# A change to a kernel

A Trainium2 kernel in Tile. Each change is traced through the code before it is run; then its result is given, and at the end why.

## The inputs

From the reference program:

~~~python
D_MODEL = 1024
BATCH = 1
SEQ = 256
DEPTH = 1
HEAD_DIM = 64
BRANCH_W = D_MODEL // 4
N_BRANCH = 4
N_HEADS = BRANCH_W // HEAD_DIM
SC_K = 3
SB_BLOCK = 128
SSM_GROUPS = 2
SSM_STATE = 64
SSM_CONV_K = 4
SSM_CHUNK = 256
SSM_CONV_DIM = BRANCH_W + 2 * SSM_GROUPS * SSM_STATE
MOBA_BLOCK = 256
MOBA_TOPK = 3
MOBA_QCHUNK = 128
SEQ_MULTIPLE = 256
FFN_HIDDEN = ((8 * D_MODEL + 3 * 256 - 1) // (3 * 256)) * 256
RMS_EPS = 1e-6
W_A_IN = 3 * BRANCH_W
W_B_IN = 3 * BRANCH_W
W_C_IN = BRANCH_W + SSM_CONV_DIM + N_HEADS
W_D_IN = 3 * BRANCH_W
W_G_IN = N_BRANCH * D_MODEL
IN_SPLITS = [W_A_IN, W_A_IN + W_B_IN, W_A_IN + W_B_IN + W_C_IN,
             W_A_IN + W_B_IN + W_C_IN + W_D_IN]
N_IN = W_A_IN + W_B_IN + W_C_IN + W_D_IN + W_G_IN
DEPTH_2 = 2
N_MIXERS = 2
RET_HEADS = 4
RET_QK_DIM = D_MODEL // RET_HEADS
RET_V_DIM = 2 * RET_QK_DIM
RET_QK_WIDTH = RET_HEADS * RET_QK_DIM
RET_V_WIDTH = RET_HEADS * RET_V_DIM
RET_IN_WIDTH = 2 * RET_QK_WIDTH + 2 * RET_V_WIDTH
def setup_inputs(seed=0):
    out = dict(first_inputs(seed))
    for name, value in second_inputs(seed + 1).items():
        if name != "x":
            out[name + "_2"] = value
    return out
def setup_inputs(seed=0):
    import zlib
    import numpy as np
    out = dict(_drawn_inputs(seed))
    spreads = {}
    factors = {}
    for name, (base, spread) in spreads.items():
        noise = np.random.default_rng([zlib.crc32(name.encode()), seed]).standard_normal(out[name].shape)
        drawn = base * np.exp(spread * noise) if base else spread * noise
        out[name] = __import__('jax').numpy.asarray(drawn.astype(out[name].dtype))
    for name, factor in factors.items():
        out[name] = (out[name] * factor).astype(out[name].dtype)
    return out
~~~

## The kernel

This version passes the check below. Parts that the changes do not touch are left out, as marked.

~~~python
from contextlib import ExitStack
import numpy as np
import concourse.bass as bass
import concourse.tile as tile
from concourse import mybir
from concourse._compat import with_exitstack
# ... lines 7 to 12 stand in the diff
P = 128
D = 1024
S = 256
KD = 8
FF = 2816
NFF = FF // P
E = 8
FE = 3584
NFE = FE // P
# ... lines 22 to 27 stand in the diff
C_SNG = 56
C_CA = 58
C_SCW = 64
C_SCB = 80
C_SD = 84
C_GN = 86
C_DTB = 102
C_ALOG = 106
C_RDL = 110
C_SMALL = 118
NCOL = 118 + 8 * 4 + 8 * 8
O_ID = 0
O_TLT = 128
O_IOTA = 256
O_BEF = 384
O_IO8 = 512
O_MD = 520
O_MS = 904
O_TLE = 1288
O_TGE = 1544
NCST = 1672
H_F2 = 2 * 134 + 1
@with_exitstack
def kernel_body(
    ctx: ExitStack,
    tc: tile.TileContext,
    xT_d: bass.AP,
    ws_d: bass.AP,
    cols_d: bass.AP,
    cst_d: bass.AP,
    rot_d: bass.AP,
    fnorm_d: bass.AP,
    out: bass.AP,
):
# ... lines 62 to 68 left out
    const = ctx.enter_context(tc.tile_pool(name="const", bufs=1))
    rawp = ctx.enter_context(tc.tile_pool(name="rawp", bufs=NRAW))
    wp = ctx.enter_context(tc.tile_pool(name="wp", bufs=1))
# ... lines 72 to 80 left out
    psp = ctx.enter_context(tc.tile_pool(name="psp", bufs=2, space=bass.MemoryType.PSUM))
    ctx.enter_context(tc.manual_schedule(engines={mybir.EngineType.PE, mybir.EngineType.SP}))
# ... lines 83 to 85 left out
    def fetch(pool):
        if nf[0] < NU:
            t = pool if isinstance(pool, bass.AP) else pool.tile([P, UN], F32, tag="raw", name="raw")
            edges = {0: (0, HQ, HU, UN), NU - 1: (0, HU, UN)}.get(nf[0], (0, UN))
            for a, b in zip(edges, edges[1:]):
# ... lines 91 to 94 left out
            raw.append((t, pool))
            nf[0] += 1
        elif isinstance(pool, bass.AP):
            nc.sync.dma_start(pool[:, 0:D], fnorm_d)
    def more_room(name, n):
        pool = ctx.enter_context(tc.tile_pool(name=name, bufs=n))
        for _ in range(n):
            fetch(pool)
    half_ = [0, 0]
    def split(scales=None, between=None):
        if not raw or (half_[1] == H_F2 and scales is None):
# ... lines 106 to 109 left out
        if scales is None:
            for o in (slice(0, HQ), slice(HQ, HU)) if half_[1] == 1 else (slice(0, HU),):
                nc.scalar.activation(out=wh[:, o], in_=r[:, o], func=AF.Copy)
                nc.vector.tensor_tensor(out=wl[:, o], in0=r[:, o], in1=wh[:, o].bitcast(F32), op=ALU.subtract)
                if between is not None and o.start == 0:
                    between()
        else:
            for t in range(2):
                o = slice(t * 512, t * 512 + 512)
                nc.scalar.activation(out=wh[:, o], in_=r[:, o], func=AF.Copy, scale=scales[:, t:t + 1])
                nc.vector.scalar_tensor_tensor(out=wl[:, o], in0=r[:, o], scalar=scales[:, t:t + 1],
                                               in1=wh[:, o].bitcast(F32), op0=ALU.mult, op1=ALU.subtract)
        wq.append((wh, wl))
        if half_[0]:
            fetch(raw.pop(0)[1])
        half_[0] ^= 1
    side = []
    def beside(gen, wait=1):
        side.append([wait, gen])
    def advance(item):
        try:
            item[0] = next(item[1]) or 1
        except StopIteration:
            side.remove(item)
    def advance_new(gen):
        item = [0, gen]
        side.append(item)
# ... lines 137 to 141 left out
    def chain(*gens):
        for g in gens:
            yield from g()
    def half(ahead=True):
# ... lines 146 to 151 left out
        return wq.pop(0)
    def bank(tag="mm", shape=(P, 2, S)):
        return psp.tile(list(shape), F32, tag=tag, name=tag, bufs={"mm": 4, "sd": 2, "dn": 2}[tag])
    mm = nc.tensor.matmul
    def mm3T(ps, u, b, xh, xl, start, stop):
# ... lines 157 to 159 left out
        mm(ps, wh[:, c], xl, start=False, stop=False)
        mm(ps, wl[:, c], xh, start=False, stop=stop)
    def unitT(xh, xl):
        ps = bank()
        for cb in range(2):
            u = half()
            for k in range(KD):
                mm3T(ps[:, cb], u, k, xh[:, k], xl[:, k], k == 0, k == KD - 1)
        return ps
    def unit_late(xh, xl, late=2):
        ps = [bank("mm", (P, S)) for _ in range(2)]
        us = []
        for cb in range(2):
            us.append(half(ahead=not cb))
            for k in range(KD - late):
                mm3T(ps[cb], us[cb], k, xh[:, k], xl[:, k], k == 0, False)
        for cb in range(2):
            for k in range(KD - late, KD):
                mm3T(ps[cb], us[cb], k, xh[:, k], xl[:, k], False, k == KD - 1)
        split()
        return ps
    def stripX(xh, xl, mid=None):
        pss = [bank("mm", (P, 512)) for _ in range(2)]
        for h in range(4):
            wh, wl = half()
            for t in range(2):
                ts_ = slice(t * P, (t + 1) * P)
                for kk in range(2):
# ... lines 188 to 190 left out
                    mm(pss[t], xl[:, k, ts_], wh[:, c], start=False, stop=False)
                    mm(pss[t], xh[:, k, ts_], wl[:, c], start=False, stop=k == KD - 1)
            if h == 1 and mid is not None:
                mid()
        return pss
    def bc2(ap):
        return ap.unsqueeze(1).to_broadcast([P, 2, S])
# ... lines 198 to 200 left out
    sm = ctx.enter_context(tc.tile_pool(name="sm", bufs=2))
    pt = ExitStack()
    TMP = pt.enter_context(tc.tile_pool(name="TMP", bufs=2, side="right"))
    pd1 = ExitStack()
    D1 = pd1.enter_context(tc.tile_pool(name="D1", bufs=1))
    pa = ExitStack()
    A = pa.enter_context(tc.tile_pool(name="A", bufs=1))
    pm = ExitStack()
    M = pm.enter_context(tc.tile_pool(name="M", bufs=1))
    cstA = M.tile([P, NCST - O_MD], F32, name="cstA")
    nc.sync.dma_start(cols, cols_d)
    for _ in range(2):
# ... lines 213 to 215 left out
    for _ in range(NRAW - 2):
        fetch(rawp)
    ident = cst[:, O_ID:O_ID + P]
    tlt = cst[:, O_TLT:O_TLT + P]
    iota1 = cst[:, O_IOTA:O_IOTA + P]
    io8 = cst[:, O_IO8:O_IO8 + 8]
    before = cst[:, O_BEF:O_BEF + 2 * E * E].rearrange("p (a e f) -> p a e f", a=2, e=E)
    mdiag, mstrict, tle, tge = (cstA[:, o - O_MD:o - O_MD + n] for o, n in
                                ((O_MD, 384), (O_MS, 384), (O_TLE, 256), (O_TGE, P)))
    ones = const.tile([P, P], F32, name="ones")
    nc.vector.memset(ones, 1.0)
# ... lines 227 to 231 left out
    xl = const.tile([P, KD, S], F32R, name="xl")
# ... lines 233 to 235 left out
    rcol = const.tile([P, 2], F32, name="rcol")
# ... lines 237 to 239 left out
    def rsqrt(dst, var, n, scale=None, eng=None):
        if scale is not None:
            v = sm.tile([P, n], F32, tag=f"rs_{n}", name="rs")
            (eng or nc.vector).tensor_scalar(out=v, in0=var, scalar1=scale, scalar2=EPS, op0=ALU.mult, op1=ALU.add)
            var = v
        nc.gpsimd.tensor_tensor(out=dst, in0=var, in1=mhalf[:, 0:n], op=ALU.pow)
    def log1p_exp(x, n):
        e, u, l, d, m = (sm.tile([P, n], F32, tag=f"sp{i}_{n}", name=f"sp{i}", bufs=1) for i in range(5))
        nc.scalar.activation(out=e, in_=x, func=AF.Abs)
        nc.scalar.activation(out=e, in_=e, func=AF.Exp, scale=-1.0)
# ... lines 250 to 252 left out
        nc.vector.tensor_scalar(out=m, in0=d, scalar1=0.0, scalar2=None, op0=ALU.is_equal)
# ... lines 254 to 259 left out
    def colsum(ssum):
        ps = bank("sd", (P, 2, 2))
        for t in range(2):
            mm(ps[:, t], ssum[:, t * P:(t + 1) * P], ones[:, 0:2], start=True, stop=True)
        return ps[:, :, 0]
    def rms_col(dst, ssum):
        rsqrt(dst, colsum(ssum), 2, 1.0 / D)
    def diag(srcs):
        dgs = [TMP.tile([P, P], F32, tag="dg", name="dg", bufs=4) for _ in srcs]
        for dg, c in zip(dgs, srcs):
            nc.vector.tensor_scalar(out=dg, in0=ident, scalar1=c, scalar2=None, op0=ALU.mult)
        return dgs
    def to_row(dgs):
        ps = bank("sd", (P, len(dgs) * P))
        for i, dg in enumerate(dgs):
            mm(ps[:, i * P:(i + 1) * P], ones, dg, start=True, stop=True)
# ... lines 276 to 278 left out
    def resplit(c, n, gcol, ssum=None, first=False):
        for j in range(c, c + n):
            g = gcol[:, j:j + 1]
            nc.scalar.activation(out=xh[:, j], in_=xT[:, j], func=AF.Copy, scale=g)
            nc.vector.scalar_tensor_tensor(out=xl[:, j], in0=xT[:, j], scalar=g, in1=xh[:, j].bitcast(F32),
                                           op0=ALU.mult, op1=ALU.subtract)
        if ssum is not None:
            sumsq(c, n, ssum, first)
    def sumsq(c, n, ssum, first, scale=None):
        for j in range(c, c + n):
            kw = {} if scale is None else {"scale": scale[:, j:j + 1]}
# ... lines 290 to 297 left out
    start.enter_context(tc.manual_schedule(engines={mybir.EngineType.Activation, mybir.EngineType.DVE}))
# ... lines 299 to 301 left out
    for _ in range(WB - 2):
        split()
    def first_sumsq():
        for c in range(0, KD, 2):
            sumsq(c, 2, ss, c == 0)
            yield 1
    with pa:
# ... lines 309 to 311 left out
        def evT(ps, name, out_ap=None):
            t = M.tile([P, 2, S], F32, name=name) if out_ap is None else out_ap
            nc.vector.tensor_tensor(out=t, in0=ps, in1=bc2(rrow), op=ALU.mult)
            return t
        def hilo(dst, j, src):
            h, l = dst
            nc.scalar.activation(out=h[:, j], in_=src, func=AF.Copy)
            nc.vector.tensor_tensor(out=l[:, j], in0=src, in1=h[:, j].bitcast(F32), op=ALU.subtract)
# ... lines 320 to 325 left out
        nc.gpsimd.tensor_tensor(out=wdt, in0=col(C_SMALL, 32).rearrange("p (k c) -> p k c", c=4),
                                in1=col(C_N1, 8).unsqueeze(2).to_broadcast([P, KD, 4]), op=ALU.mult)
# ... lines 328 to 332 left out
        def moba(j, qT, kT, vb):
            s = [bank("sd", (P, 2, S)) for _ in range(2)]
# ... lines 335 to 347 left out
            for t, c in T01:
                nc.vector.tensor_reduce(out=mx[:, :, t], in_=p[:, :, c], axis=AX.X, op=ALU.max)
# ... lines 350 to 353 left out
            for t, c in T01:
                nc.vector.tensor_reduce(out=l[:, :, t], in_=p[:, :, c], axis=AX.X, op=ALU.add)
# ... lines 356 to 566 left out
        def branch(c, gt):
            u = half()
            tt = []
            for ip in range(2):
# ... lines 571 to 577 left out
                tt.append(t)
# ... lines 579 to 585 left out
        for c in range(4, KD, 2):
            gg = []
            for _ in range(2):
                g = B.tile([P, 4, S], F32, tag="gate2", name="gate2")
                for h in range(2):
                    ps = unitT(xh, xl)
                    nc.vector.tensor_tensor(out=g[:, 2 * h:2 * h + 2], in0=ps, in1=bc2(rrow), op=ALU.mult)
                    nc.scalar.activation(out=g[:, 2 * h:2 * h + 2], in_=g[:, 2 * h:2 * h + 2], func=AF.Sigmoid)
                gg.append(g)
# ... lines 595 to 607 left out
    def ffn(after):
        with ExitStack() as pf:
            H = pf.enter_context(tc.tile_pool(name="H", bufs=1))
            T = pf.enter_context(tc.tile_pool(name="T", bufs=2))
# ... lines 612 to 614 left out
            def act(j, ps):
# ... lines 616 to 621 left out
                nc.scalar.activation(out=hh[:, j], in_=s, func=AF.Copy)
                nc.vector.tensor_tensor(out=hl[:, j], in0=s, in1=hh[:, j].bitcast(F32), op=ALU.subtract)
            ps0 = unitT(xh, xl)
            rms_col(rcol, ss)
            ps1 = unitT(xh, xl)
            rms_row(rrow, rcol)
            act(0, ps0)
            act(1, ps1)
            for j in range(2, NFF):
                act(j, unitT(xh, xl))
            b = 0
            for c in range(KD):
                ps = bank("mm", (P, S))
                for j in range(NFF):
                    if b % 8 == 0:
                        u = half()
# ... lines 638 to 642 left out
    def after1(c):
        resplit(c, 1, gmix, ss, c == 0)
        sumsq(c, 1, ss2, c == 0, scale=col(C_FG, 8))
    ffn(after1)
    with ExitStack() as pr:
        R = pr.enter_context(tc.tile_pool(name="R", bufs=1))
        R2 = pr.enter_context(tc.tile_pool(name="R2", bufs=2))
# ... lines 650 to 658 left out
        def rowscale_cols():
            v, a = (sm.tile([P, 2], F32, tag=f"rs_q{i}", name="rs_q", bufs=1) for i in range(2))
            nc.vector.tensor_scalar(out=v, in0=colsum(ss), scalar1=1.0 / D, scalar2=EPS, op0=ALU.mult, op1=ALU.add)
            nc.vector.tensor_scalar(out=a, in0=colsum(ss2), scalar1=1.0 / D, scalar2=None, op0=ALU.mult)
            nc.vector.scalar_tensor_tensor(out=a, in0=v, scalar=EPS, in1=a, op0=ALU.mult, op1=ALU.add)
            rsqrt(rcol2, a, 2)
            rsqrt(rcol, v, 2)
        def rotate(ps, tag):
# ... lines 667 to 671 left out
            nc.gpsimd.tensor_tensor(out=o[:, 0], in0=a[:, 0], in1=b[:, 1], op=ALU.subtract)
            nc.gpsimd.tensor_tensor(out=o[:, 1], in0=b[:, 0], in1=a[:, 1], op=ALU.add)
            return o
        def scores(h, q, k):
            ps = bank("sd", (P, 2, S))
# ... lines 677 to 683 left out
            yield 1
        def ret_av(h, v):
            for t in range(2):
                ps = bank("sd", (P, 512))
# ... lines 688 to 696 left out
                nc.vector.tensor_scalar(out=yn, in0=ps, scalar1=mv[:, 0:1], scalar2=r, op0=ALU.subtract, op1=ALU.mult)
                yn_t[h, t] = yn
                yield 1
        def ret_y(h):
            for bp in range(2):
                ps = bank("dn", (P, 2, S))
# ... lines 703 to 706 left out
                for b in range(2):
                    j = 4 * h + 2 * bp + b
                    g = col(C_GN + j)
                    nc.scalar.activation(out=yh[:, j], in_=ps[:, b], func=AF.Copy, scale=g)
                    nc.vector.scalar_tensor_tensor(out=yl[:, j], in0=ps[:, b], scalar=g, in1=yh[:, j].bitcast(F32),
                                                   op0=ALU.mult, op1=ALU.subtract)
            yield 1
        def scores_av(h, q, k, v):
            yield from scores(h, q, k)
            yield from ret_av(h, v)
# ... lines 717 to 719 left out
        for h in range(4):
            pq = unitT(xh, xl)
# ... lines 722 to 725 left out
            pk = unitT(xh, xl)
# ... lines 727 to 729 left out
            vps = stripX(xh, xl, mid=rows0 if h == 0 else None)
# ... lines 731 to 739 left out
            for t in range(2):
                nc.scalar.activation(out=v[:, t], in_=vps[t], func=AF.Copy, scale=rcol2[:, t:t + 1])
# ... lines 742 to 745 left out
            gps = stripX(xh, xl)
            gs = R2.tile([P, 2, 512], F32, tag="gs", name="gs", bufs=1)
            with tc.high_priority(HP):
                for t in range(2):
                    nc.scalar.activation(out=gs[:, t], in_=gps[t], func=AF.Silu, scale=rcol2[:, t:t + 1])
                    nc.vector.tensor_tensor(out=yn_t[h, t], in0=yn_t[h, t], in1=gs[:, t], op=ALU.mult)
            beside(ret_y(h), 2 if h == 3 else 3)
            if h == 1:
                rms_row(rrow2, rcol)
# ... lines 755 to 757 left out
        for c in range(KD):
            ps = bank("mm", (P, S))
            for j in range(16):
                if j % 8 == 0:
                    u = half()
# ... lines 763 to 768 left out
    Q = ctx.enter_context(tc.tile_pool(name="Q", bufs=1))
    acc = Q.tile([P, 2, D], F32, name="acc")
    identr = Q.tile([P, P], F32R, name="identr")
    nc.gpsimd.tensor_copy(out=identr, in_=ident)
    wrg = Q.tile([P, KD, E], F32, name="wrg")
    nc.gpsimd.tensor_tensor(out=wrg, in0=col(C_SMALL + 32, 64).rearrange("p (k c) -> p k c", c=E),
                            in1=col(C_FFN1, 8).unsqueeze(2).to_broadcast([P, KD, E]), op=ALU.mult)
    th = xh.rearrange("p (t a) s -> p t (a s)", t=2)
    tl = xl.rearrange("p (t a) s -> p t (a s)", t=2)
    if R3N:
        more_room("raw3p", R3N)
    with ExitStack() as pn:
        N = pn.enter_context(tc.tile_pool(name="N", bufs=1))
        zh = N.tile([P, KD, S], F32R, name="zh")
        zl = N.tile([P, KD, S], F32R, name="zl")
        f1h, f1l = half()
        fg = {}
        FW = 258
        def along_d(g):
            f = fg[g] = [N.tile([P, 2, FW], F32R, tag=f"f{n}", name=f"f{n}", bufs=3) for n in "hl"]
            for t in range(2):
                ts_ = slice(t * P, (t + 1) * P)
                ps = bank("mm", (P, FW))
                for kk in range(2):
# ... lines 793 to 795 left out
                    mm(ps, xl[:, k, ts_], f1h[:, c], start=False, stop=False)
                    mm(ps, xh[:, k, ts_], f1l[:, c], start=False, stop=kk == 1)
                nc.scalar.activation(out=f[0][:, t], in_=ps, func=AF.Copy)
                nc.vector.tensor_tensor(out=f[1][:, t], in0=ps, in1=f[0][:, t].bitcast(F32), op=ALU.subtract)
# ... lines 800 to 805 left out
        def along_s(g):
            f = fg[g]
            q, p = (bank("mm", (P, S)) for _ in range(2))
            p128 = bank("sd", (P, S))[0:1]
# ... lines 810 to 814 left out
            with tc.high_priority(HP):
                nc.scalar.activation(out=sn, in_=q, func=AF.Copy)
                nc.vector.tensor_tensor(out=z[:, 1], in0=p, in1=sn, op=ALU.add)
                nc.scalar.activation(out=z[0:1, 1], in_=p128, func=AF.Copy)
                nc.vector.tensor_tensor(out=z[:, 0], in0=p, in1=sn, op=ALU.subtract)
                for i in (1, 0):
                    nc.scalar.activation(out=zh[:, 2 * g + i], in_=z[:, i], func=AF.Copy)
                    nc.vector.tensor_tensor(out=zl[:, 2 * g + i], in0=z[:, i], in1=zh[:, 2 * g + i].bitcast(F32), op=ALU.subtract)
        along_d(0)
        along_d(1)
        with tc.high_priority(HP):
            rms_col(rcol, ss)
            split(rcol)
# ... lines 828 to 831 left out
        f2h, f2l = wq.pop(0)
# ... lines 833 to 835 left out
        lps2 = [bank("sd", (P, E)) for _ in range(2)]
        def to_tok(src, c, tag):
            ps = bank(tag, (P, 2, S))
            for t in range(2):
                for b in range(2):
                    nc.tensor.transpose(ps[:, t, b * P:(b + 1) * P], src[c + b][:, t * P:(t + 1) * P], ident)
# ... lines 842 to 846 left out
        def tokens(c):
            ps, o = to_tok(xg, c, "dn")
            nc.scalar.activation(out=th[:, :, o], in_=ps, func=AF.Copy)
            nc.vector.tensor_tensor(out=tl[:, :, o], in0=ps, in1=th[:, :, o].bitcast(F32), op=ALU.subtract)
        def tok_gen(c):
# ... lines 852 to 854 left out
            yield 1
        for cc in range(4):
# ... lines 857 to 860 left out
            for j in (c, c + 1):
                xg[j] = N.tile([P, S], F32, tag="xg", name="xg", bufs=4)
                nc.scalar.activation(out=xg[j], in_=xT[:, j], func=AF.Copy, scale=col(C_FFN1 + j))
# ... lines 864 to 868 left out
        pos = Q.tile([P, 2, E], F32, name="pos")
        posu = Q.tile([P, 2, E], F32, name="posu")
        ntok = Q.tile([P, E], I32, name="ntok")
        L = Q.tile([P, 2, E], F32, name="L")
        cnt = Q.tile([P, 2, E], F32, name="cnt")
        both = Q.tile([P, 2, E], F32, name="both")
        dif = N.tile([P, 2, E, E], F32, tag="sn", name="dif", bufs=2)
        cmpt = N.tile([P, 2, E, 2, E], F32, tag="z", name="cmpt", bufs=1)
        logits(6)
        with tc.high_priority(HP):
            for t in range(2):
                nc.vector.tensor_copy(out=L[:, t], in_=lps2[t])
            nc.vector.tensor_tensor(out=dif, in0=L.unsqueeze(2).to_broadcast([P, 2, E, E]),
                                    in1=L.unsqueeze(3).to_broadcast([P, 2, E, E]), op=ALU.subtract)
            for t in range(2):
                for i, op in enumerate((ALU.is_ge, ALU.is_gt)):
                    nc.vector.scalar_tensor_tensor(out=cmpt[:, t, :, i], in0=dif[:, t], scalar=0.0, in1=before[:, i],
                                                   op0=op, op1=ALU.mult)
            nc.vector.tensor_reduce(out=cnt, in_=cmpt.rearrange("p t e a f -> p t e (a f)"), axis=AX.X, op=ALU.add)
            nc.vector.tensor_scalar(out=both, in0=cnt, scalar1=2.0, scalar2=None, op0=ALU.is_lt)
        tokens(6)
        for c in range(0, KD, 2):
            ps, o = to_tok(xT_, c, "mm")
            nc.scalar.activation(out=acc[:, :, o], in_=ps, func=AF.Copy)
        ps = bank("sd", (P, 3, E))
        mm(ps[:, 0], tlt, both[:, 0], start=True, stop=True)
        mm(ps[:, 1], tlt, both[:, 1], start=True, stop=False)
        mm(ps[:, 1], ones, both[:, 0], start=False, stop=True)
        mm(ps[:, 2], ones, both[:, 0], start=True, stop=False)
        mm(ps[:, 2], ones, both[:, 1], start=False, stop=True)
        with tc.high_priority(HP):
            nc.vector.scalar_tensor_tensor(out=pos.rearrange("p a b -> p (a b)"),
                                           in0=ps[:, 0:2].rearrange("p a b -> p (a b)"),
                                           scalar=1.0, in1=both.rearrange("p a b -> p (a b)"), op0=ALU.add, op1=ALU.mult)
            nc.vector.tensor_scalar(out=posu[:, 0], in0=ps[:, 2], scalar1=HS + 0.5, scalar2=float(HS), op0=ALU.is_lt, op1=ALU.mult)
# ... lines 904 to 913 stand in the diff
        tmp = Q.tile([P, 2, E], F32, name="tmp8")
        for i in range(2):
            nc.vector.tensor_scalar(out=sel[i], in0=cnt, scalar1=float(i), scalar2=None, op0=ALU.is_equal)
            nc.vector.tensor_tensor(out=tmp, in0=sel[i], in1=L, op=ALU.mult)
            nc.vector.tensor_reduce(out=w12[i], in_=tmp, axis=AX.X, op=ALU.add)
        nc.vector.tensor_tensor(out=w12[1], in0=w12[1], in1=w12[0], op=ALU.subtract)
        nc.vector.tensor_tensor(out=w12[1], in0=w12[1], in1=rcol, op=ALU.mult)
        yield
        nc.scalar.activation(out=w12[1], in_=w12[1], func=AF.Exp)
        yield
        nc.vector.tensor_scalar(out=w12[0], in0=w12[1], scalar1=1.0, scalar2=None, op0=ALU.add)
        nc.vector.reciprocal(out=w12[0], in_=w12[0])
        nc.vector.tensor_tensor(out=w12[1], in0=w12[1], in1=w12[0], op=ALU.mult)
        for i in range(2):
            nc.vector.tensor_tensor(out=sel[i], in0=sel[i], in1=w12[i].unsqueeze(2).to_broadcast([P, 2, E]), op=ALU.mult)
        nc.vector.tensor_tensor(out=gts, in0=sel[0], in1=sel[1], op=ALU.add)
        ovf = Q.tile([P, 2], F32, name="ovf")
        nc.vector.tensor_scalar(out=tmp, in0=pos, scalar1=float(P), scalar2=None, op0=ALU.is_gt)
        nc.vector.tensor_reduce(out=ovf, in_=tmp, axis=AX.X, op=ALU.add)
        yield
# ... lines 934 to 939 stand in the diff
    xT_flat = xT.rearrange("p a b -> p (a b)")
    fetch(xT_flat)
    fn = xT_flat[:, 0:D]
    with ExitStack() as pe:
        G = pe.enter_context(tc.tile_pool(name="G", bufs=1))
        G2 = pe.enter_context(tc.tile_pool(name="G2", bufs=2))
# ... lines 946 to 959 stand in the diff
                ps = bank("mm", (P, 512))
                for i, (src, t) in enumerate(((th, 0), (th, 1), (tl, 0), (tl, 1))):
                    mm(ps, so[:, t], src[:, t, o], start=i == 0, stop=i == 3)
                xs[hf] = G2.tile([P, 512], F32, tag=("sg", "h")[hf], name="xs", bufs=1)
                nc.scalar.activation(out=xs[hf], in_=ps, func=AF.Copy)
            def tokens_of(hf):
                ps = bank("sd", (P, 4, P))
                for b in range(4):
                    nc.tensor.transpose(ps[:, b], xs[hf][:, b * P:(b + 1) * P], ident)
# ... lines 969 to 985 stand in the diff
            def nexth(**kw):
                if hooks and n[0] in hooks:
                    hooks[n[0]]()
                n[0] += 1
                return half_fn(**kw)
            def hi_lo(x, items, packed):
                for out_, k, wh, wl, first, last in items:
                    xk = x[:, k].rearrange("p a b -> p (a b)")
                    if packed:
                        e = xk[:, HS:HS + P]
                        mm(out_, e, wh, start=first, stop=False)
                    else:
                        e = xk[:, 0:P]
                        mm(out_, e, wh, start=first, stop=False)
                        mm(out_, xk[:, P:2 * P], wh, start=False, stop=False)
                    mm(out_, e, wl, start=False, stop=last)
            def either(f):
                if few[0] is None:
                    f(False)
                else:
                    with tc.If(few[0] > HS) as c:
# ... lines 1007 to 1012 left out
            def strip(mid=None, at=2):
                ps = bank("mm", (P, 512))
                for h in range(4):
                    w = nexth()
                    if h == at and mid is not None:
                        mid()
                    hi_lo(ex, strip_items(ps, h, w), False)
                return ps
            def pair(f, then=None):
                w = [nexth(ahead=then is None), nexth(ahead=False)]
                either(lambda packed: f(w, packed))
                if then is not None:
                    then()
                if half_fn is half:
                    for _ in range(1 if then is None else 2):
                        split()
            def gate_strip(s, mid=None, at=2):
                ps = strip(mid, at)
                sg[s] = G2.tile([P, 512], F32, tag="sg", name="sg", bufs=1)
                nc.scalar.activation(out=sg[s], in_=ps, func=AF.Silu, scale=rs)
            def up_strip(s):
                ps = bank("mm", (P, 512))
                def prod():
                    hq[s] = G2.tile([P, 512], F32, tag="h", name="h", bufs=1)
                    nc.vector.scalar_tensor_tensor(out=hq[s], in0=ps, scalar=rs, in1=sg[s], op0=ALU.mult, op1=ALU.mult)
                for h in (0, 2):
                    pair(lambda w, packed: [hi_lo(ex, strip_items(ps, h + i, w[i]), packed) for i in range(2)],
# ... lines 1040 to 1042 left out
            def turn(s):
                ps = bank("sd", (P, 4, P))
                def f(packed):
                    for b in range(4):
                        src = hq[s][:, b * P:(b + 1) * P]
                        if packed:
                            mm(ps[:, b], src, fold, start=True, stop=True)
                        else:
                            nc.tensor.transpose(ps[:, b], src, ident)
                either(f)
                hx = G2.tile([P, 4, 2, P], F32R, tag="hx", name="hx")
                nc.scalar.activation(out=hx[:, :, 0], in_=ps, func=AF.Copy)
                nc.vector.tensor_tensor(out=hx[:, :, 1], in0=ps, in1=hx[:, :, 0].bitcast(F32), op=ALU.subtract)
                ht[s] = hx
            def down_item(s, b, w, hf):
                c = slice(hf * 512, hf * 512 + 512)
                return pd[hf], b, w[0][:, c], w[1][:, c], s == 0 and b == 0, s == 6 and b == 3
            def down(s, mid=None):
                def blocks(b0):
                    pair(lambda w, packed: hi_lo(ht[s], [down_item(s, b0 + i, w[i], hf) for i in range(2) for hf in range(2)],
                                                 packed))
                blocks(0)
                if mid is not None:
                    mid()
                if s < 6:
                    blocks(2)
                else:
                    w = [nexth(), nexth(ahead=False)]
                    for hf in range(2):
                        either(lambda packed: hi_lo(ht[s], [down_item(s, b, w[b - 2], hf) for b in (2, 3)], packed))
                        with tc.high_priority(HP):
                            result(hf)
                    if half_fn is half:
# ... lines 1076 to 1081 stand in the diff
                nc.vector.tensor_tensor(out=yl, in0=pd[hf], in1=yh.bitcast(F32), op=ALU.subtract)
                res.append((yh, yl))
            gate_strip(0)
            if n_of is not None:
                few[0] = n_of()
            up_strip(0)
            for s in range(1, 7):
                gate_strip(s, lambda: turn(s - 1), 3 if s == 1 else 2)
                up_strip(s)
                down(s - 1, (lambda: turn(6)) if s == 6 else None)
            down(6)
            return res
        def combine(res, sot, gcol, hfs=range(2)):
            for hf in hfs:
                yh, yl = res[hf]
                for t in range(2):
                    ps = bank("sd", (P, 512))
                    mm(ps, sot[:, t], yh, start=True, stop=False)
                    mm(ps, sot[:, t], yl, start=False, stop=True)
                    o = slice(hf * 512, hf * 512 + 512)
# ... lines 1102 to 1132 stand in the diff
        r = Q.tile([P, 2], F32, name="fr")
        def out_sumsq(hf):
            o = slice(hf * 512, hf * 512 + 512)
            for t in range(2):
                sq = G2.tile([P, 512], F32, tag="sg", name="sqf", bufs=1)
                nc.scalar.activation(out=sq, in_=acc[:, t, o], func=AF.Square, accum_out=v4[:, t, hf:hf + 1])
        def out_rms():
            nc.gpsimd.tensor_tensor(out=v, in0=v4[:, :, 0], in1=v4[:, :, 1], op=ALU.add)
            rsqrt(r, v, 2, 1.0 / D, nc.gpsimd)
        for hf in range(2):
            combine(*last, (hf,))
            out_sumsq(hf)
        out_rms()
        with tc.tile_pool(name="O", bufs=1) as O:
            ecur = O.tile([P, E], F32, name="ecur")
            emask = O.tile([P, E], F32, name="emask")
            epos = O.tile([P, 2], F32, name="epos")
            egts = O.tile([P, 2], F32, name="egts")
            etmp = O.tile([P, 2, E], F32, name="etmp")
            with tc.If(n_over[0] + n_over[1] > 0):
                nc.vector.tensor_copy(out=ecur, in_=io8)
                with tc.For_i(0, E, 1) as ev:
                    nc.vector.tensor_scalar(out=emask, in0=ecur, scalar1=-8.0, scalar2=None, op0=ALU.is_equal)
                    for src, dst in ((pos, epos), (gts, egts)):
                        nc.vector.tensor_tensor(out=etmp, in0=src, in1=emask.unsqueeze(1).to_broadcast([P, 2, E]), op=ALU.mult)
                        nc.vector.tensor_reduce(out=dst, in_=etmp, axis=AX.X, op=ALU.add)
                    nc.vector.tensor_scalar(out=epos, in0=epos, scalar1=float(-P), scalar2=None, op0=ALU.add)
                    cnt_ = [0]
                    cur_ = []
                    def ohalf(ahead=True):
                        i, h = divmod(cnt_[0], 2)
                        if h == 0:
                            t = rawp.tile([P, UN], F32, tag="raw", name="oraw")
                            nc.sync.dma_start(t, ws_d[bass.ds(ev * UE + (NU - E * UE + i), 1)].rearrange("a p n -> p (a n)"))
                            cur_[:] = [t]
                        r = cur_[0][:, h * HU:(h + 1) * HU]
                        wh, wl = (x[:, cnt_[0] % WB] for x in ring)
                        nc.scalar.activation(out=wh, in_=r, func=AF.Copy)
# ... lines 1171 to 1179 stand in the diff
                    out_sumsq(hf)
                out_rms()
        for hf in range(2):
            o = slice(hf * 512, hf * 512 + 512)
            for t in range(2):
                nc.vector.scalar_tensor_tensor(out=acc[:, t, o], in0=acc[:, t, o], scalar=r[:, t:t + 1], in1=fn[:, o],
                                               op0=ALU.mult, op1=ALU.mult)
                nc.sync.dma_start(out[t * P:(t + 1) * P, o], acc[:, t, o])
def _T2(blocks):
    a = np.stack(blocks)
    n = a.shape[0] // 16
    return np.ascontiguousarray(a.reshape(n, 16, P, P).transpose(0, 2, 1, 3)).reshape(n, P, UN)
def _wT(W, cbs):
    return _T2([W[k * P:(k + 1) * P, c:c + P] for c in cbs for k in range(W.shape[0] // P)])
def _wX(W, c0s):
    o = []
    for c in c0s:
        a = W[:, c:c + 512].reshape(-1, 4, P, 512)
        o.append(np.ascontiguousarray(a.transpose(0, 2, 1, 3)).reshape(-1, P, UN))
    return np.concatenate(o)
def _fourier():
    i = np.arange(256)
    ang = 2.0 * np.pi * ((i[:, None] * i[None, :]) % 256) / 256.0
    c, s = np.cos(ang), np.sin(ang)
    u = np.zeros((P, UN), np.float64)
# ... lines 1205 to 1212 left out
def pack(inputs):
# ... lines 1214 to 1224 left out
    def gates(cs):
        parts.append(_wT(w, [og + i * D + c * P for c in cs for i in range(4)]))
    def branches(cs):
        parts.append(_T2([wb[i, k * P:(k + 1) * P, c * P:(c + 1) * P] for c in cs for i in range(4) for k in range(2)]))
# ... lines 1229 to 1233 left out
    parts.append(_wT(f["w_o"][0], range(0, D, P)))
    gu = f["w_gate_up"][0]
    parts.append(_wT(gu, [c for j in range(NFF) for c in (j * P, FF + j * P)]))
    parts.append(_wT(f["w_down"][0], range(0, D, P)))
    rw = f["ret_w_in_2"][0]
    for h in range(4):
        parts.append(_wT(rw, [h * 256, h * 256 + 128, 1024 + h * 256, 1024 + h * 256 + 128]))
        parts.append(_wX(rw, [2048 + h * 512, 4096 + h * 512]))
    parts.append(_wT(f["ret_w_out_2"][0], range(0, D, P)))
    dg, du = f["dense_w_gate_2"][0], f["dense_w_up_2"][0]
    parts.append(_T2([m[k * P:(k + 1) * P, j * P:(j + 1) * P] for j in range(NFF) for m in (dg, du) for k in range(KD)]))
    parts.append(_wT(f["dense_w_down_2"][0], range(0, D, P)))
    parts.append(_fourier())
    order = np.concatenate([np.arange(128), [128], np.arange(255, 128, -1)])
    order = (np.arange(4)[:, None] * 256 + order[None, :]).reshape(-1)
    parts.append(_wT(f["fnet_w_out_2"][0][order], range(0, D, P)))
    for e in range(E):
        g, u = f["moe_w_gate_2"][0, e], f["moe_w_up_2"][0, e]
        dn = np.ascontiguousarray(f["moe_w_down_2"][0, e].reshape(14, 2, P, D).transpose(0, 2, 1, 3)).reshape(14, P, UN)
        for s in range(7):
            parts.append(_wX(g, [512 * s]))
            parts.append(_wX(u, [512 * s]))
            if s:
                parts.append(dn[2 * s - 2:2 * s])
        parts.append(dn[12:14])
    ws = np.concatenate(parts)
    cols = np.zeros((P, NCOL), np.float32)
# ... lines 1261 to 1279 left out
    wr = f["moe_router_2"][0].reshape(KD, P, E)
    cols[:, C_SMALL + 32:C_SMALL + 96] = wr.transpose(1, 0, 2).reshape(P, 64)
    i = np.arange(P)
    cst = np.zeros((P, NCST), np.float32)
# ... lines 1284 to 1295 left out
    bef = np.arange(E)[None, :] < np.arange(E)[:, None]
    cst[:, O_BEF:O_BEF + 2 * E * E] = np.stack([bef, ~bef]).reshape(-1)
    cst[:, O_IO8:O_IO8 + 8] = np.arange(8) - 8
    half = 128
    inv = np.float32(10000.0) ** (-np.arange(half, dtype=np.float32) / np.float32(half))
    ang = (np.arange(S, dtype=np.float32)[None, :] * inv.astype(np.float32)[:, None]).astype(np.float32)
    rot = np.zeros((P, 6 * S), np.float32)
# ... lines 1303 to 1310 left out
    fnorm = np.ascontiguousarray(np.broadcast_to(f["final_norm_2"], (P, D)))
    return {"xT": xT, "ws": ws, "cols": cols, "cst": cst, "rot": rot, "fnorm": fnorm}
def kernel(**inputs):
# ... lines 1314 to 1318 left out
    for name, a in pack(inputs).items():
        arrays[f"in_{name}_dram"] = a
        args.append(nc.dram_tensor(f"in_{name}_dram", a.shape, mybir.dt.from_np(a.dtype), kind="ExternalInput").ap())
    args.append(nc.dram_tensor("out_0_dram", (S, D), F32, kind="ExternalOutput").ap())
# ... lines 1323 to 1325 left out
    return r.results[0]["out_0_dram"].reshape(1, S, D)
~~~

## The check

Each version is built for the chip and then run in the instruction-level simulator with its race detector on. The run must end, and the outputs must be finite and agree with the reference within bounds. A version can fail by a data race, a semaphore race, a deadlock, NaN or inf, wrong values, a read of memory that it has not written, or a refusal by the build. The simulator fills memory that was never written with NaN and refuses most reads of bytes that still belong to an earlier tile. Tile gives a tile its slot at its first write; tiles of one tag take their slots in the order in which the code first writes them, while other ready work may be reordered; a deadlock over slots is found when the kernel is built.

## Change 1, to the kernel above

~~~diff
--- before.py
+++ after.py
@@ -7,6 +7,7 @@
 F32 = mybir.dt.float32
 F32R = mybir.dt.float32r
 I32 = mybir.dt.int32
+U32 = mybir.dt.uint32
 AF = mybir.ActivationFunctionType
 ALU = mybir.AluOpType
 AX = mybir.AxisListType
@@ -22,6 +23,7 @@
 UN = 2048
 UE = 42
 HS = P // 2
+ZROW = (E - 1) * P
 EPS = 1e-6
 NEG = -1.0e30
 C_N1, C_N2, C_FG, C_MIX0, C_MIX1, C_FFN0, C_FFN1 = (8 * i for i in range(7))
@@ -904,10 +906,20 @@
             nc.vector.tensor_tensor(out=posu[:, 1], in0=pos[:, 1], in1=posu[:, 0], op=ALU.add)
             nc.vector.tensor_tensor(out=posu[:, 0], in0=pos[:, 0], in1=posu[:, 0], op=ALU.add)
         nc.vector.tensor_copy(out=ntok, in_=ps[:, 2])
+        rti = Q.tile([P, 2, E, 3], F32, name="rti")
+        ps = bank("sd", (P, 2))
+        mm(ps, tlt, ones[:, 0:2], start=True, stop=True)
+        for t in range(2):
+            nc.vector.tensor_scalar(out=rti[:, t, :, 1], in0=ps[:, 0:1].to_broadcast([P, E]), scalar1=float(t * P),
+                                    scalar2=None, op0=ALU.add)
         colss = colsum(ss)
         finish_rms = lambda: rsqrt(rcol, colss, 2, 1.0 / D)
     gts = Q.tile([P, 2, E], F32, name="gts")
     ovi = Q.tile([P, 2], I32, name="ovi")
+    rows_of = Q.tile([P, 2, 2, 2], U32, name="rows_of")
+    dram = ctx.enter_context(tc.tile_pool(name="dram", bufs=1, space=bass.MemoryType.DRAM))
+    x_d = dram.tile([S, D], F32, name="x_d")
+    y_d = dram.tile([ZROW + 1, D], F32, name="y_d")
     def weights_of_tokens():
         sel = [Q.tile([P, 2, E], F32, name=f"sel{i}") for i in range(2)]
         w12 = [Q.tile([P, 2], F32, name=f"w{i}") for i in range(2)]
@@ -934,6 +946,29 @@
         ps = bank("sd", (P, 2))
         mm(ps, ones, ovf, start=True, stop=True)
         nc.vector.tensor_copy(out=ovi, in_=ps)
+        nc.vector.tensor_copy(out=rti[:, :, :, 2], in_=gts)
+        nc.vector.tensor_copy(out=rti[:, :, :, 0], in_=rcol.unsqueeze(2).to_broadcast([P, 2, E]))
+        yield
+        own = Q.tile([P, 2, E], F32, name="own")
+        own2 = Q.tile([P, 2, E], F32, name="own2")
+        row = Q.tile([P, 2, E], F32, name="row")
+        nc.vector.tensor_scalar(out=own, in0=pos, scalar1=float(P), scalar2=None, op0=ALU.is_le)
+        nc.vector.memset(own[:, :, E - 1], 0.0)
+        for t in range(2):
+            nc.vector.scalar_tensor_tensor(out=row[:, t], in0=io8, scalar=float(P), in1=pos[:, t], op0=ALU.mult, op1=ALU.add)
+        nc.vector.tensor_tensor(out=own2, in0=posu, in1=pos, op=ALU.subtract)
+        nc.vector.scalar_tensor_tensor(out=own2, in0=own2, scalar=1.0 / HS, in1=own, op0=ALU.mult, op1=ALU.mult)
+        yield
+        rowf = Q.tile([P, 2, 2, 2], F32, name="rowf")
+        for i in range(2):
+            for j, (o, add) in enumerate(((own, E * P - 1 - ZROW), (own2, E * P - 1 + HS - ZROW))):
+                m = sel[0]
+                nc.vector.scalar_tensor_tensor(out=m, in0=cnt, scalar=float(i), in1=o, op0=ALU.is_equal, op1=ALU.mult)
+                nc.vector.scalar_tensor_tensor(out=m, in0=row, scalar=float(add), in1=m, op0=ALU.add, op1=ALU.mult)
+                nc.vector.tensor_reduce(out=rowf[:, i, j], in_=m, axis=AX.X, op=ALU.add)
+            yield
+        nc.vector.tensor_scalar(out=rows_of.rearrange("p a b c -> p (a b c)"), in0=rowf.rearrange("p a b c -> p (a b c)"),
+                                scalar1=float(ZROW), scalar2=None, op0=ALU.add)
     pt.close()
     wp3 = ctx.enter_context(tc.tile_pool(name="wp3", bufs=1))
     extra[:] = [half_[1], [wp3.tile([P, WX, HU], F32R, name=f"extra{n}") for n in "hl"]]
@@ -946,14 +981,15 @@
         fold = tlt
         for h in range(2):
             nc.gpsimd.tensor_tensor(out=fold[:, h * HS:(h + 1) * HS], in0=ident[:, 0:HS], in1=ident[:, HS:P], op=ALU.add)
-        def gather(posc, posuc):
+        store_of_tokens = xl.rearrange("p a b -> p (a b)").bitcast(F32)
+        n_gather = [0]
+        def gather(posc, posuc, e=0):
             so = G2.tile([P, 2, P], F32R, tag="so", name="so")
             for t in range(2):
                 for c, o in ((posc, slice(0, HS)), (posuc, slice(HS, P))):
                     nc.vector.tensor_scalar(out=so[:, t, o], in0=iota1[:, o], scalar1=c(t), scalar2=None, op0=ALU.is_equal)
             ex = G.tile([P, KD, 2, P], F32R, tag="ex", name="ex")
-            sot = G2.tile([P, 2, P], F32R, tag="sot", name="sot")
-            rs = G2.tile([P, 1], F32, tag="rsl", name="rsl")
+            rs = G2.tile([P, 3], F32, tag="rsl", name="rsl")
             xs = {}
             def rows(hf):
                 o = slice(hf * 512, hf * 512 + 512)
@@ -969,17 +1005,31 @@
                 ks = slice(4 * hf, 4 * hf + 4)
                 nc.scalar.activation(out=ex[:, ks, 0], in_=ps, func=AF.Copy)
                 nc.vector.tensor_tensor(out=ex[:, ks, 1], in0=ps, in1=ex[:, ks, 0].bitcast(F32), op=ALU.subtract)
-            def rest():
-                ps = bank("sd", (P, 2 * P + 2))
+            def of_slots(c0=0, n=3, src=None):
+                ps = bank("sd", (P, n))
+                for t in range(2):
+                    mm(ps, so[:, t].bitcast(F32), (rti[:, t, e] if src is None else src(t))[:, c0:c0 + n], start=t == 0, stop=t == 1)
+                nc.scalar.activation(out=rs[:, c0:c0 + n], in_=ps, func=AF.Copy)
+            def fetch_rows():
+                of_slots()
+                idx = G2.tile([P, 1], U32, tag="idx", name="idx")
+                nc.scalar.activation(out=idx, in_=rs[:, 1:2], func=AF.Copy)
+                n_gather[0] ^= 1
+                x = store_of_tokens[:, n_gather[0] * D:(n_gather[0] + 1) * D]
+                nc.gpsimd.indirect_dma_start(out=x, out_offset=None, in_=x_d[:, :],
+                                             in_offset=bass.IndirectOffsetOnAxis(ap=idx, axis=0))
+                xs[0], xs[1] = x[:, 0:512], x[:, 512:1024]
+            def one_hot_rows():
+                sot = G2.tile([P, 2, P], F32R, tag="sot", name="sot", bufs=1)
+                ps = bank("sd", (P, 2 * P))
                 for t in range(2):
                     mm(ps[:, t * P:(t + 1) * P], so[:, t], identr, start=True, stop=True)
-                for t in range(2):
-                    mm(ps[:, 2 * P:2 * P + 1], so[:, t].bitcast(F32), rcol[:, t:t + 1], start=t == 0, stop=t == 1)
-                nc.scalar.activation(out=rs, in_=ps[:, 2 * P:2 * P + 1], func=AF.Copy)
-                nc.scalar.activation(out=sot.rearrange("p a b -> p (a b)"), in_=ps[:, 0:2 * P], func=AF.Copy)
-            return ex, sot, rs, [lambda: rows(0), lambda: tokens_of(0), lambda: rows(1), lambda: tokens_of(1), rest]
-        def experts(ex, rs, half_fn, hooks=None, n_of=None):
+                nc.scalar.activation(out=sot.rearrange("p a b -> p (a b)"), in_=ps, func=AF.Copy)
+                return sot
+            return ex, rs, rows, tokens_of, of_slots, fetch_rows, one_hot_rows
+        def experts(ex, rs3, half_fn, hooks=None, n_of=None, rows=None):
             pd = [bank("dn", (P, 512)) for _ in range(2)]
+            rs = rs3[:, 0:1]
             n = [0]
             few = [None]
             sg, hq, ht = {}, {}, {}
@@ -1076,6 +1126,13 @@
                         split()
             res = []
             def result(hf):
+                if rows is not None:
+                    if not hf:
+                        res.append(G2.tile([P, 2, 512], F32, tag="hx", name="yw"))
+                    nc.scalar.activation(out=res[0][:, hf], in_=pd[hf], func=AF.Copy, scale=rs3[:, 2:3])
+                    if hf:
+                        nc.scalar.dma_start(rows, res.pop().rearrange("p a b -> p (a b)"))
+                    return
                 y = G2.tile([P, 2, 512], F32R, tag="hx", name="y")
                 yh, yl = y[:, 0], y[:, 1]
                 nc.scalar.activation(out=yh, in_=pd[hf], func=AF.Copy)
@@ -1102,31 +1159,52 @@
                     nc.vector.scalar_tensor_tensor(out=acc[:, t, o], in0=ps, scalar=gcol(t), in1=acc[:, t, o],
                                                    op0=ALU.mult, op1=ALU.add)
         def gath(e):
-            return gather(lambda t: pos[:, t, e:e + 1], lambda t: posu[:, t, e:e + 1])
+            return gather(lambda t: pos[:, t, e:e + 1], lambda t: posu[:, t, e:e + 1], e)
         def n_of(e):
             return nc.values_load(ntok[0:1, e:e + 1], engines=[mybir.EngineType.PE], min_val=0, max_val=S)
         nxt = gath(0)
-        for i in (0, 2, 1, 3):
-            nxt[3][i]()
+        rows, tokens_of = nxt[2:4]
+        for hf in range(2):
+            rows(hf)
+        for hf in range(2):
+            tokens_of(hf)
         finish_rms()
         while len(wq) < WB + WX - 1:
             split()
-        last = None
+        for t in range(2):
+            nc.gpsimd.dma_start(x_d[t * P:(t + 1) * P], th[:, t].bitcast(F32))
+        for t in range(2):
+            nc.gpsimd.dma_start(x_d[t * P:(t + 1) * P], tl[:, t].bitcast(F32), accum_op=ALU.add)
+        zeros = store_of_tokens[0:1, 0:D]
+        nc.gpsimd.memset(zeros, 0.0)
+        nc.gpsimd.dma_start(y_d[ZROW:ZROW + 1], zeros)
+        def add_up():
+            for i in range(2):
+                for j in range(2):
+                    for t in range(2):
+                        nc.gpsimd.indirect_dma_start(
+                            out=acc[:, t], out_offset=None, in_=y_d[:, :],
+                            in_offset=bass.IndirectOffsetOnAxis(ap=rows_of[:, i, j, t:t + 1], axis=0), compute_op=ALU.add)
+        sots = []
         order = ExitStack()
         order.enter_context(tc.manual_schedule(engines={mybir.EngineType.Activation, mybir.EngineType.DVE}))
         for e in range(E):
-            ex, sot, rs, _ = nxt
-            if last:
-                hooks = {4: lambda a=last: combine(*a, (0,)), 14: lambda a=last: combine(*a, (1,))}
-            else:
+            ex, rs3, _, _, of_slots, _, one_hot_rows = nxt
+            hooks = {}
+            if e == 0:
                 steps = weights_of_tokens()
-                hooks = {3: nxt[3][4], **{h: lambda: next(steps, None) for h in (12, 16, 18, 28)}}
+                hooks = {3: lambda: of_slots(0, 1, lambda t: rcol[:, t:t + 1]),
+                         **{h: lambda: next(steps, None) for h in (12, 16, 18, 28, 34, 46, 48, 50)},
+                         40: lambda: of_slots(2, 1)}
             if e + 1 < E:
                 nxt = gath(e + 1)
-                hooks.update(zip((77, 79, 80, 82, 83), nxt[3]))
-            last = (experts(ex, rs, half, hooks, lambda: n_of(e)), sot, lambda t, e=e: gts[:, t, e:e + 1])
+                hooks.update({60: nxt[5], 79: lambda f=nxt[3]: f(0), 82: lambda f=nxt[3]: f(1)})
+            else:
+                hooks = {8: lambda: sots.append(one_hot_rows()), 12: add_up}
+            last = experts(ex, rs3, half, hooks, lambda: n_of(e), y_d[e * P:(e + 1) * P] if e + 1 < E else None)
             if e == 0:
                 n_over = [nc.values_load(ovi[0:1, t:t + 1], min_val=0, max_val=2 * S) for t in range(2)]
+        last = (last, sots[0], lambda t: gts[:, t, E - 1:E])
         order.close()
         v4 = Q.tile([P, 2, 2], F32, name="v4")
         v = Q.tile([P, 2], F32, name="fv")
@@ -1171,9 +1249,11 @@
                         nc.vector.tensor_tensor(out=wl, in0=r, in1=wh.bitcast(F32), op=ALU.subtract)
                         cnt_[0] += 1
                         return wh, wl
-                    oex, osot, ors, steps = gather(lambda t: epos[:, t:t + 1], lambda t: epos[:, t:t + 1])
-                    for f in steps:
-                        f()
+                    oex, ors, _, tokens_of, _, fetch_rows, one_hot_rows = gather(*[lambda t: epos[:, t:t + 1]] * 2)
+                    fetch_rows()
+                    for hf in range(2):
+                        tokens_of(hf)
+                    osot = one_hot_rows()
                     combine(experts(oex, ors, ohalf), osot, lambda t: egts[:, t:t + 1])
                     nc.vector.tensor_scalar(out=ecur, in0=ecur, scalar1=-1.0, scalar2=None, op0=ALU.add)
                 for hf in range(2):
~~~

### Trace

1. The diff, hunk by hunk:
 - `U32` and `ZROW = 896` are added.
 - The router tail gains `rti` [P,2,E,3] in Q, one `sd` bank and two DVE writes to column 1.
 - `rows_of` U32 [P,2,2,2] and DRAM tiles `x_d` [256,1024] and `y_d` [897,1024] are added.
 - `weights_of_tokens` gains `rti` columns 2 and 0, `own`, `own2`, `row`, `rowf`, and further yields.
 - `gather` loses its list and returns `of_slots`, `fetch_rows`, `one_hot_rows`. `rs` widens to 3 columns, `sot` drops to bufs=1, and `idx` is new. The two halves of `xl` become a token store.
 - `experts` stores a scaled `yw` (tag `hx`) to `y_d` by ACT DMA.
 - The driver writes `x_d`, the zero row and `add_up`, with new hook numbers.
 - The overflow loop uses the new helpers.

2. Token numbers. `mm(ps, tlt, ones[:, 0:2])`: `pos` is (tlt product + 1)·both, and slots are matched against `iota1`. `tlt` is therefore the strict prefix, and the product with ones is the partition number, 0..127. Adding `t * P` gives 0..255. `fold = tlt` overwrites the matrix later, but the matmul precedes it in program order and the overwrite is a tracked write-after-read. The bank is read before `colss` takes its own.

3. Does every step of the generator run, and in time? The segments are: weight difference; Exp; through `ovf`; `ovi` plus `rti` columns 2 and 0; `own`, `row`, `own2`; i=0; i=1; `rows_of`. That is eight, against hooks 12, 16, 18, 28, 34, 46, 48, 50: eight. An expert makes 7·12 = 84 `nexth` calls, 0..83, so all fire. Segment 4 runs at 28. Hook 40 reads `rti[:, t, 0]` column 2 and hook 60 reads all three columns for e=1. Both follow it.

4. Is a column of `rs` read unwritten for e=0? Hook 3 writes column 0 before the first Silu, which follows half 3. Hook 40 writes column 2 before `result`, which follows half 83. Column 1 stays unwritten, and only `fetch_rows` reads it, which e=0 never calls. For e≥1 `of_slots()` writes all three.

5. Gathered indices. The slot matrix is one-hot and bitcast to F32, and the product with values below 256 sums exactly one term per filled slot. ACT copies fp32 `rs[:,1:2]` to U32 `idx`. Empty slots give 0, so token 0's row is loaded where zeros stood before. Does that leak? `rs` column 0 is 0 there, so Silu(0)=0, the up product is 0, and the stored row is scaled by column 2, also 0. All values stay finite.

6. Packed mode. When an expert has at most 64 tokens, `posu = pos + 64`, so slots 0..63 and 64..127 hold the same tokens. `rs`, built through `so`, is duplicated likewise. The down output then holds the high part in rows 0..63 and the low part in rows 64..127. The old combine added both through `sot`. The new form needs row pos−1 and row pos+63.

7. Row arithmetic. `row = io8*128 + pos` with io8 = e−8. Adding 127 (1024−1−896) and then ZROW gives 128e + pos − 1. For e=0, pos=1: −1024+1+127+896 = 0. For e=6, pos=128: −256+128+127+896 = 895. The j=1 case adds 64, under `own2 = (posu−pos)/64·own`: 1 when packed, 0 otherwise. For e=7, for pos>128, or for unpacked j=1 the mask is zero and the index is 896, the zero row. Unselected experts with pos=0 pass `is_le`, but `cnt == i` removes them. All rows lie inside 897.

8. Who writes `y_d` before `add_up`? Experts 0..6 write rows 0..895 and the GpSimd DMA writes row 896. `add_up` is called at hook 12 of e=7, after all of those in program order; its `y_d[:, :]` operand covers every row. The Trainium skill warns that a DMA reading an earlier DMA's output needs the completion wait and that an accumulate loses a concurrent write. Here the four accumulates per `acc[:, t]` name the same tile, so write-after-write dependencies serialize them. Destinations inside one DMA are unique; only sources repeat.

9. `x_d`: `th` is stored, then `tl` is accumulated on the same rows from the GpSimd queue. The skill ties accumulate to that queue, and both sides are F32 after the bitcast. Both target one tracked DRAM tile. High plus low restores the token row, as the old four matmuls did.

10. Reuse of `xl`. `rows(hf)` for e=0 and the accumulating DMA read `tl` before `memset(zeros)` in program order. `zeros` lies in half 0. e=1 fetches to half 1, e=2 to half 0, after the zero-row DMA has read it. A half is overwritten two experts later, after its `tokens_of` transposes. No later F32R read of `xl` appears. The overflow loop uses one fixed half, tracked per trip.

11. Slots. `hx` has two: turn(5) and turn(6) hold them during down(5). `yw` takes turn(5)'s slot once down(5) is finished, and down(6) needs only the other. The next expert's first transpose takes turn(6)'s slot after down(6). No cycle results from the ACT DMA, since the data it stores come from earlier ACT writes only. `rsl` and `so` have two slots and at most two live tiles. `sot` with one slot serves e=7, then the loop after its combine. `ex` (one slot) is rewritten at hook 79, while up(6) reads its last at half 75.

12. Banks and `sd` use: hook 60 lies before the up pair of s=5 and hooks 40, 79, 82 before down pairs, all outside the conditional PE blocks. Each takes one short `sd` bank. e=7's result list still holds (yh, yl), and `combine(*last, (hf,))` receives the rebuilt triple.

13. Overflow loop: `gather(*[...] * 2)` leaves e=0, so `rti[:, t, 0]` supplies the right rcol and token number; its third column goes unused, with gates coming from `egts`. The unpack of seven values matches.

14. Legality and space. GpSimd touches only SBUF and DRAM here; PSUM outputs are read by ACT and DVE. U32 outputs take exact integers. Q grows by about half a KiB while one `sot` buffer of 1 KiB goes. The Trainium skill does not state whether an indirect gather may carry a `compute_op` into SBUF or require a zero base offset. That is the residual doubt.

15. Weighing: no traced place fails. The riskiest access is the chain of accumulating gathers from `y_d` into `acc`. It is closed by the shared `acc[:, t]` destination and by `y_d[:, :]` depending on all eight stores. The forecast is a pass, with some doubt over the builder's treatment of the indirect accumulate.

Verdict before the run: it passes the check (chance of passing: 77 in 100).

### Result

The version passed the check. It also gave the right result on a Trainium2 chip.

## Why change 1 passed

A near version was refused by the build:

~~~text
ValueError: Not enough space for pool "G2" with 15.125 kb per partition, max_allocated=0 in MemoryType.SB. There was 12.375 kb per partition left
  Pool allocated at kernel.py:980
  line 1404, in kernel: kernel_body(tc, *args)
~~~

From that version to this one:

~~~diff
--- before.py
+++ after.py
@@ -920,5 +920,5 @@
     dram = ctx.enter_context(tc.tile_pool(name="dram", bufs=1, space=bass.MemoryType.DRAM))
     x_d = dram.tile([S, D], F32, name="x_d")
-    y_d = dram.tile([ZROW + 16, D], F32, name="y_d")
+    y_d = dram.tile([ZROW + 1, D], F32, name="y_d")
     def weights_of_tokens():
         sel = [Q.tile([P, 2, E], F32, name=f"sel{i}") for i in range(2)]
@@ -1132,5 +1132,5 @@
                     nc.scalar.activation(out=res[0][:, hf], in_=pd[hf], func=AF.Copy, scale=rs3[:, 2:3])
                     if hf:
-                        nc.sync.dma_start(rows, res.pop().rearrange("p a b -> p (a b)"))
+                        nc.scalar.dma_start(rows, res.pop().rearrange("p a b -> p (a b)"))
                     return
                 y = G2.tile([P, 2, 512], F32R, tag="hx", name="y")
@@ -1176,5 +1176,5 @@
         for t in range(2):
             nc.gpsimd.dma_start(x_d[t * P:(t + 1) * P], tl[:, t].bitcast(F32), accum_op=ALU.add)
-        zeros = G.tile([1, D], F32, tag="zr", name="zr")
+        zeros = store_of_tokens[0:1, 0:D]
         nc.gpsimd.memset(zeros, 0.0)
         nc.gpsimd.dma_start(y_d[ZROW:ZROW + 1], zeros)
~~~

The place nearest to breaking is SBUF space, at the source of the zero row. The near version held it in `G.tile([1, D], F32, tag="zr", name="zr")`. Bass reserves a tile's bytes on all 128 partitions, so one row of 1024 floats costs 4 KiB per partition. The message shows the result: `G2` needs 15.125 KiB and 12.375 KiB is left, 2.75 KiB short.

The need recounts: `so` 2, `sot` 1, `sg` 2, `h` 2, `hx` 8 KiB, and two slots each of `rsl` and `idx` at 32 bytes. With `zeros = store_of_tokens[0:1, 0:D]` the 4 KiB go, leaving 16.375 KiB, or 1.25 KiB spare. The limit comes from the message. The DRAM row count and the queue of the expert store, which also differ, take no SBUF; their own effect was not run.

The alias is sound by code order. `zeros` lies in half 0 of `xl`. The last reader of `tl` there, the `accum_op=ALU.add` store, comes earlier. The e=1 fetch goes to half 1, since `n_gather[0] ^= 1` starts from 0, and e=2 returns to half 0 after the zero-row DMA. Tile orders these tracked accesses. The four accumulating gathers per `acc[:, t]` are likewise ordered by their shared destination, as the DMA skill page requires.

The trace in hindsight. The forecast was right. Step 10 decided the alias: `zeros` in half 0, written after the last read of `tl`. Step 14 touched space only in outline. Recounted, Q gains 448 bytes and `idx` 64, against 1024 freed by single-buffered `sot`, a net fall of 512 bytes; the step left `idx` out. It never noted that the aliased `zeros` avoids a 4 KiB tile, the risk the near run exposed. The recounts of 84 halves, eight segments against eight hooks, rows 0 to 895 plus 896, and eight stores hold. The result settles the open doubt of step 14: the indirect gather with `compute_op=ALU.add` into SBUF builds, and gives right values in the simulator and on the chip.

To carry over. When a change adds a small helper tile to a nearly full SBUF, count its free-dimension bytes on every partition even if it has one row; if it aliases an old buffer instead, check the last reader before it and the next writer after it.
